# A change to a kernel

A Trainium2 kernel in raw Bass. Each change is traced through the code before it is run; then its result is given, and at the end why.

## The inputs

From the reference program:

~~~python
D_MODEL = 1024
BATCH = 1
SEQ = 256
DEPTH = 1
CHUNK = 64
D_RNN = 1024
RNN_BLOCKS = 16
RNN_BLOCK_DIM = D_RNN // RNN_BLOCKS
CONV_WIDTH = 4
LRU_C = 8.0
N_HEADS = 16
N_KV_HEADS = 4
HEAD_DIM = 64
D_ATTN = N_HEADS * HEAD_DIM
D_KV = N_KV_HEADS * HEAD_DIM
IDX_HEADS = 8
IDX_DIM = 64
TOPK_MAX = 256
D_FF = 4 * D_MODEL
N_BRANCHES = 2
EPS = 1e-6
SPLITS = (D_RNN, D_RNN, D_ATTN, D_KV, D_KV, IDX_HEADS * IDX_DIM, IDX_DIM, IDX_HEADS, N_BRANCHES * D_MODEL)
D_IN = D_RNN + D_RNN + D_ATTN + D_KV + D_KV + IDX_HEADS * IDX_DIM + IDX_DIM + IDX_HEADS + N_BRANCHES * D_MODEL
ATTN_HEADS = 4
QK_DIM = 64
V_DIM = 2 * QK_DIM
ATTN_WIDTH = ATTN_HEADS * V_DIM
ROPE_DIM = QK_DIM // 4
ROPE_THETA = 500000.0
Q_BLOCK = 128
HYENA_WIDTH = D_MODEL // 2
HYENA_ORDER = 2
FILTER_BANDS = 16
FILTER_EMB = 2 * FILTER_BANDS + 1
FILTER_HIDDEN = 64
DECAY_TARGET = 1e-2
FAST_DECAY_PCT = 0.3
SLOW_DECAY_PCT = 1.5
Q_COLS = ATTN_HEADS * 2 * QK_DIM
K_COLS = ATTN_HEADS * 2 * QK_DIM
def setup_inputs(seed=0):
    out = dict(first_inputs(seed))
    for name, value in second_inputs(seed + 1).items():
        if name != "x":
            out[name + "_2"] = value
    return out
def setup_inputs(seed=0):
    import zlib
    import numpy as np
    out = dict(_drawn_inputs(seed))
    spreads = {}
    factors = {'norm1_w': 2.788,
     'rg_ba': 8.0,
     'rg_bx': 8.0,
     'q_norm_w': 8.0,
     'k_norm_w': 8.0,
     'idx_k_norm_w': 3.891,
     'gate_b': 8.0,
     'norm2_w': 2.713,
     'norm1_g_2': 6.416,
     'short_conv_b_2': 8.0,
     'q_norm_g_2': 35.842,
     'k_norm_g_2': 42.098,
     'lambda_q1_2': 64.0,
     'lambda_k1_2': 32.542,
     'lambda_q2_2': 6.429,
     'lambda_k2_2': 200.0,
     'subln_g_2': 58.568,
     'filt_w1_2': 3.664,
     'filt_b1_2': 8.0,
     'filt_w2_2': 3.409,
     'filt_b2_2': 8.0,
     'filt_w3_2': 3.402,
     'filt_b3_2': 8.0,
     'filt_w_out_2': 3.257,
     'filt_freq_2': 8.0,
     'norm2_g_2': 23.841}
    for name, (base, spread) in spreads.items():
        noise = np.random.default_rng([zlib.crc32(name.encode()), seed]).standard_normal(out[name].shape)
        drawn = base * np.exp(spread * noise) if base else spread * noise
        out[name] = __import__('jax').numpy.asarray(drawn.astype(out[name].dtype))
    for name, factor in factors.items():
        out[name] = (out[name] * factor).astype(out[name].dtype)
    return out
~~~

## The kernel

This version passes the check below. Parts that the changes do not touch are left out, as marked.

~~~python
import math
from contextlib import ExitStack
import numpy as np
import concourse.bass as bass
from concourse import mybir
F32 = mybir.dt.float32
F32R = mybir.dt.float32r
ALU = mybir.AluOpType
ACT = mybir.ActivationFunctionType
AX = mybir.AxisListType
P = 128
T = 256
TT = T // P
D = 1024
KD = D // P
KV_HEADS, DH = 4, 64
# ... lines 17 to 23 left out
EXPERTS, CAP = 16, 32
GROUP = P // CAP
GROUPS = EXPERTS // GROUP
HY = 512
UNIT = 4096
RING = 2
PIECE = 4
# ... lines 31 to 37 left out
for _n, _w in (("norm1", 8), ("conv_w", 32), ("conv_b", 8), ("ba", 8), ("bx", 8), ("lam", 8), ("gate_b", 16),
               ("norm2", 8), ("norm1_2", 8), ("norm2_2", 8)):
# ... lines 40 to 47 left out
def constants():
# ... lines 49 to 87 left out
    parts = [("ident", np.eye(P)), ("mean_d", np.full((P, P), 1 / D)), ("mean_64", half),
# ... lines 89 to 91 left out
             ("decay", tiles(decay)), ("iota", np.tile(np.arange(CAP), (P, EXPERTS)))]
    cols, at = {}, 0
    for name, a in parts:
        cols[name] = (at, a.shape[1])
        at += a.shape[1]
    return np.ascontiguousarray(np.concatenate([a for _, a in parts], 1).astype(np.float32)), cols
def two_layers(nc, I, table, cols, out):
    with ExitStack() as ctx:
        sems = {}
        def S(name):
            if name not in sems:
                sems[name] = ctx.enter_context(nc.semaphore(name.replace(" ", "_")))
            return sems[name]
        def sb(name, shape):
            t = ctx.enter_context(nc.sbuf_tensor(name, shape, F32))
            return t[tuple(slice(None) for _ in shape)]
# ... lines 108 to 122 left out
        small = sb("small", [P, 256])
# ... lines 124 to 129 left out
        bank = [ctx.enter_context(nc.psum_tensor(f"bank{b}", [P, 512], F32)) for b in range(8)]
        emptied = [S(f"bank{b} emptied") for b in range(8)]
# ... lines 132 to 134 left out
        def V(name, k=0):
            return vec[:, VEC[name] + k:VEC[name] + k + 1]
        def area(at, *shape):
            n = int(np.prod(shape))
            v = arena[:, at:at + n]
# ... lines 140 to 144 left out
        at = {}
# ... lines 146 to 149 left out
        ident, mean_d, mean_64, mean_128 = C("ident"), C("mean_d"), C("mean_64"), C("mean_128")
# ... lines 151 to 153 left out
        far = C("far").rearrange("p (q k) -> p q k", q=2)
        row0 = C("row0")
        eps = small[:, 0:1]
        mx = small[:, 8:12]
        nmx = small[:, 12:16]
        rsum = small[:, 20:24]
        lru_c = small[:, 24:32]
        lw = [small[:, 32 + 8 * i:40 + 8 * i] for i in range(6)]
        iw = small[:, 80:96]
        lam = small[:, 96:104]
# ... lines 164 to 169 stand in the diff
        decay_a = area(0, 8, T)
        xc = area(2080, 8, T)
        ra = area(4128, 8, T)
        ri = area(6176, 8, T)
        gate = area(8224, 8, T)
        qT = area(10272, 8, T)
        yatt = qT
        kpad = area(12320, KV_HEADS, 2, T)
        merged = area(12320, 8, T)
        vtok = area(14368, 2, T)
# ... lines 180 to 220 left out
        x2 = area(4096, 2, D)
        un = area(6144, 2, D)
        h2T = area(8192, 8, T)
        eo = area(8192, D)
# ... lines 225 to 230 left out
        pick = area(11584, 2, (GROUPS + 1) * P)
        pickw = area(12864, 2, GROUPS * P)
        spreadT = area(13888, GROUPS, T)
        spread = area(14912, T)
        xg = area(15168, 8, P)
        hs = area(16192, D)
        hh = area(17216, D)
        hhT = area(18240, 8, P)
        def hidbuf(l):
            return hid3 if l == 2 else farg[0:64, 2 + l, :]
        w_in, w_in_2 = I["w_in"][0], I["w_in_2"][0]
# ... lines 242 to 246 left out
        for w in (I["w_o_attn"][0], I["w_o_rnn"][0], I["w_out"][0]):
            units += [cols512(w, 0), cols512(w, 512)]
        FF_IN = len(units)
        FF_OUT = FF_IN + 8
        units += [cols512(I["w_ff_in"][0], 512 * c) for c in range(8)]
        units += [I["w_ff_out"][0][:, P * c:P * c + P].rearrange("(k p) c -> p k c", p=P) for c in range(8)]
        L2 = len(units)
        for c in (HY2, HY2 + 512, HY2 + 1024, Q2, K2, V2, G2, G2 + 512, G2 + 1024, G2 + 1536):
            units.append(cols512(w_in_2, c))
        for w in (I["w_branch_hyena_2"][0], I["w_branch_attn_2"][0]):
            units.append(w.rearrange("(k p) c -> p k c", p=P))
# ... lines 258 to 263 stand in the diff
                    parts_room[:, UNIT:2 * UNIT], area(0, UNIT)]
        MOE_RING = len(moe_room)
        loaded = [S(f"ring slot {s} loaded") for s in range(RING)]
# ... lines 267 to 273 stand in the diff
        def piece_of(n, p):
            if FF_OUT <= n < L2:
                return slot_view(n, 32)[:, PIECE * (p % UNIT_PIECES):PIECE * (p % UNIT_PIECES) + PIECE, :]
            t, q = (p % UNIT_PIECES) // 2, p % 2
            return slot_view(n, 8)[:, PIECE * q:PIECE * q + PIECE, t * P:t * P + P]
        def rows(ap):
            return ap.rearrange("(r c) -> r c", c=P)
        vec_loads = []
        for name, key in (("norm1", "norm1_w"), ("conv_b", "conv_b"), ("ba", "rg_ba"), ("bx", "rg_bx"), ("lam", "rg_lambda"),
                          ("norm2", "norm2_w"), ("norm1_2", "norm1_g_2"), ("norm2_2", "norm2_g_2"),
                          ("sconv_b", "short_conv_b_2")):
            vec_loads.append((name, rows(I[key][0])))
        for name, key in (("conv_w", "conv_w"), ("gate_b", "gate_b"), ("sconv_w", "short_conv_w_2")):
            vec_loads.append((name, I[key][0].rearrange("j (r c) -> (j r) c", c=P)))
        for name, key in (("qn", "q_norm_w"), ("kn", "k_norm_w"), ("ikn", "idx_k_norm_w"), ("qn2", "q_norm_g_2"),
                          ("kn2", "k_norm_g_2"), ("fb1", "filt_b1_2"), ("fb2", "filt_b2_2"), ("fb3", "filt_b3_2"),
                          ("freq", "filt_freq_2")):
            vec_loads.append((name, I[key]))
        vec_loads.append(("subln", I["subln_g_2"]))
        vec_loads = ([v for v in vec_loads if VEC[v[0]] < ROWS_A], [v for v in vec_loads if VEC[v[0]] >= ROWS_A])
        block = ctx.enter_context(nc.Block())
        use = [0] * 8
        bank_of, dense_at, used_at = {}, {}, {}
        seq = {"bank": 0, "dense": 0}
# ... lines 298 to 310 left out
        @block.tensor
        def _(pe):
            def take(b, job):
# ... lines 314 to 317 left out
                return bank[b]
# ... lines 319 to 321 left out
            def mm(o, l, r, first=True, last=True):
                return nc.tensor.matmul(o, lhsT=l, rhs=r, start=first, stop=last)
            def slot_ready(n):
# ... lines 325 to 327 left out
                pe.wait_ge(loaded[n % RING], 16 * (n // RING + 1))
            def dense_bank(job):
                b = seq["bank"] % 4
                seq["bank"] += 1
                return take(b, job)
            def dense_done(ins, job):
                seq["dense"] += 1
                dense_at[job] = ("dense", seq["dense"])
                used_at[job[0]] = ("dense", seq["dense"])
                ins.then_inc(S("dense"), 1)
            def dense(n, h, src, nk=8):
# ... lines 339 to 342 left out
                for t in range(2):
                    for k in range(nk):
                        c = (2 * h + t) * P
                        last = mm(ps[:, t * T:t * T + T], w[:, k, c:c + P], src[:, k, :], k == 0, k == nk - 1)
                dense_done(last, (n, h))
            def dense_split(n, h, h_set):
                ps = dense_bank((n, h))
                for t in range(2):
                    for q in range(KD // PIECE):
                        p = first_piece[(n, h)] + 2 * t + q
                        pe.wait_ge(S("pieces split"), p + 1)
                        for k in range(PIECE):
                            kk = PIECE * q + k
                            if t == 0:
                                pe.wait_ge(S("h split"), KD * h_set + kk + 1)
                            for m, (a, b) in enumerate(((0, 0), (0, 1), (1, 0))):
                                last = mm(ps[:, t * T:t * T + T], w_part[a][:, p % PIECES, k, :], h_part[b][:, kk, :],
                                          kk == 0 and m == 0, kk == KD - 1 and m == 2)
# ... lines 361 to 363 left out
            def token_major(n, h, t, src, lo, hi):
                w = slot_view(n, 8)
                ps = bank[bank_of[(n, h)][0]]
                o = ps[:, t * T:t * T + hi - lo] if hi - lo == T else ps[:, :]
                for k in range(KD):
                    last = mm(o, src[:, k, t * P:t * P + P], w[:, k, lo:hi], k == 0, k == KD - 1)
                return last
            def norm_stats(n):
                ps = take(5, ("stats", n))
                for k in range(KD):
                    pe.wait_ge(S("squares"), n * KD + k + 1)
                    last = mm(ps[:, 0:T], mean_d, hT[:, k, :], k == 0, k == KD - 1)
                last.then_inc(S("norm stats"), 1)
            def head_stats(i, n=512):
                ps = take(7, ("heads", i))
                pe.wait_ge(S("head squares"), i + 1)
                mm(ps[:, 0:n], mean_64, sqr[:, i % 2, 0:n]).then_inc(S("head stats"), 1)
            pe.wait_ge(S("tables loaded"), 16)
            pe.wait_ge(S("x loaded"), 16)
            for b in range(4):
                ps = take(4 + b, ("x", b))
                for k in (2 * b, 2 * b + 1):
                    for t in range(TT):
                        c = (k % 2) * T + t * P
                        last = nc.tensor.transpose(ps[:, c:c + P], xtok[:, t, k * P:k * P + P], ident)
                last.then_inc(S("x turned"), 1)
            def turn_vectors(s, n):
                if s == 0:
                    pe.wait_ge(S("vectors 0 loaded"), 16 * len(vec_loads[0]))
                else:
                    pe.wait_ge(S("vectors 1 loaded"), 16 * len(vec_loads[1][0::2]))
                    pe.wait_ge(S("vectors 1 loaded by pool"), 16 * len(vec_loads[1][1::2]))
                ps = take(7 * s, ("vec", s))
                nc.tensor.transpose(ps[:, 0:n], vrows[0:n, s, :], ident[0:n, 0:n]).then_inc(S(f"vectors {s} turned"), 1)
            turn_vectors(0, ROWS_A)
            def filter_layer(l):
                if l == 0:
                    pe.wait_ge(S("filter loaded"), 48)
                    w, src = fw[0:33, 0, :], C("emb")[0:33, :]
                else:
                    pe.wait_ge(S("filter hidden"), l)
                    w, src = fw[0:64, l, :], hidbuf(l - 1)
                ps = take(6, ("filter", l))
                mm(ps[0:64, 0:T], w, src).then_inc(S("filter layer"), 1)
            norm_stats(0)
            pe.wait_ge(S("normed"), KD)
            dense(0, 0, hT)
# ... lines 411 to 416 left out
            pe.wait_ge(S("indexer weights loaded"), 16)
# ... lines 418 to 433 left out
            def index_scores(a):
# ... lines 435 to 440 left out
                mm(ps[:, 0:2 * keys], iqT[:, t, q * P:q * P + P], ikpad[:, :, 0:keys]).then_inc(S("index scores"), 1)
# ... lines 442 to 492 left out
            for k in range(KD):
                pe.wait_ge(S("conv"), k + 1)
                if k == 0:
                    pe.wait_ge(S("block weights loaded"), 64)
                ps = take(4 + k % 4, ("rg", k))
                mm(ps[:, 0:T], wa[:, k, :], xc[:, k, :])
                mm(ps[:, T:2 * T], wx[:, k, :], xc[:, k, :]).then_inc(S("rg"), 1)
# ... lines 500 to 504 left out
            def filters(o):
                for jt in range(2):
                    for d in range(2):
                        ps = take(4 + 2 * jt + d, ("filter out", o, jt, d))
                        c = o * 1024 + d * 512
                        mm(ps[:, :], hid3[0:64, jt * P:jt * P + P], fwo[0:64, c:c + 512]).then_inc(S("filter out"), 1)
            def spectrum(o):
                pe.wait_ge(S("filter halves"), 2 * (o + 1))
                for m in range(5):
                    ps = take((4, 6, 7)[m % 3], ("spec", o, m))
                    src = fdif if m in (2, 3) else fsum
# ... lines 516 to 522 left out
            pe.wait_ge(S("filter out loaded"), 32)
# ... lines 524 to 529 left out
            pe.wait_ge(S("late tables loaded"), 16)
# ... lines 531 to 538 left out
            with pe.Fori(0, 4, 1) as i:
                for j in range(4):
                    pe.wait_ge(emptied[j], i + ub[j])
                    for t in range(2):
                        for q in range(KD // PIECE):
                            p = 4 * j + 2 * t + q
                            pe.wait_ge(S("pieces split"), i * 16 + (FF_PIECES + p + 1))
                            for k in range(PIECE):
                                kk = PIECE * q + k
                                if p < 2:
                                    pe.wait_ge(S("h split"), 3 * KD + kk + 1)
# ... lines 550 to 556 left out
            with pe.Fori(0, 4, 1) as i:
                for c in range(2):
                    pe.wait_ge(emptied[c], i + ub[c])
                    for q in range(UNIT_PIECES):
# ... lines 561 to 563 left out
                        for k in range(PIECE):
                            kk = PIECE * q + k
# ... lines 566 to 576 left out
            def rope(i):
                wait_taken((L2 + 3 + i // 2, i % 2))
                ps = take(7, ("rope", i))
                mm(ps[:, :], C("perm"), rot).then_inc(S("rotated"), 1)
            def turn_hy(w):
                pe.wait_ge(S("short conv"), 4 * w + 4)
                for t in range(TT):
                    ps = take(4 + t, ("hy turn", w, t))
                    for k in range(4):
                        last = nc.tensor.transpose(ps[:, k * P:k * P + P], hyc[:, 4 * w + k, t * P:t * P + P], ident)
                    last.then_inc(S("hy turned"), 1)
            def to_freq(o, banks):
# ... lines 589 to 593 left out
                for m in range(2):
                    for part in range(2):
                        ps = take(banks[m][part], ("freq", o, m, part))
                        for t in range(TT):
                            c = part * T + m * P
                            last = mm(ps[:, :], fwd[:, t, c:c + P], ztok[:, t, :], t == 0, t == 1)
                        last.then_inc(S("freq"), 1)
            def to_time(o, banks):
                pe.wait_ge(S("products"), 2 * (o + 1))
                for t in range(2):
                    ps = take(banks[t], ("hy time", o, t))
                    if o == 0:
                        for m in range(4):
                            last = mm(ps[:, :], inv[:, m, t * P:t * P + P], ya[:, m, :], m == 0, m == 3)
                    else:
                        for c in range(2):
                            for m in range(4):
                                cc = (2 * t + c) * P
                                last = mm(ps[:, c * T:c * T + T], ya[:, m, cc:cc + P], inv[:, m, :], m == 0, m == 3)
                    last.then_inc(S("hy time"), 1)
            dense(L2 + 3, 0, hT)
            head_stats(6)
            turn_hy(0)
            dense(L2 + 3, 1, hT)
# ... lines 618 to 620 left out
            dense(L2 + 4, 0, hT)
# ... lines 622 to 624 left out
            dense(L2 + 4, 1, hT)
# ... lines 626 to 634 left out
            def att2_scores(a):
# ... lines 636 to 638 left out
                mm(ps[:, :], q2[:, h, q * P:q * P + P], kpad2[:, h, :, :]).then_inc(S("att2 scores"), 1)
            def att2_turn(a):
                pe.wait_ge(S("probs2"), a + 1)
                ps = take(5, ("turn2", a))
                for kt in range(TT):
                    last = nc.tensor.transpose(ps[:, kt * P:kt * P + P], prob2[:, 0, kt * P:kt * P + P], ident)
                last.then_inc(S("probs2 turned"), 1)
            def att2_out(h):
# ... lines 647 to 650 left out
                for kt in range(TT):
                    last = mm(ps[:, 0:T], v2[:, kt, h * P:h * P + P], aT[:, kt, :], kt == 0, kt == 1)
                last.then_inc(S("att2 out"), 1)
            def sub_stats(h):
                pe.wait_ge(S("out2 squares"), h + 1)
                ps = dense_bank(("sub", h))
                mm(ps[:, 0:T], mean_128, sqr[:, 0, 0:T]).then_inc(S("sub stats"), 1)
# ... lines 658 to 671 left out
            for h in range(4):
                dense(L2 + 10, h, hyo, 4)
            for h in range(4):
                wait_taken(("out2", h))
            for h in range(4):
                dense(L2 + 11, h, att, 4)
            for t in range(TT):
                for h in range(2):
                    ps = take(4 + 2 * t + h, ("x2", t, h))
                    for k in range(4):
                        last = nc.tensor.transpose(ps[:, k * P:k * P + P], xT[:, 4 * h + k, t * P:t * P + P], ident)
                    last.then_inc(S("x2 turned"), 1)
            pe.wait_ge(S("merged2"), 4)
            def turn_un(t):
                pe.wait_ge(S("un ready"), t + 1)
                for i in range(2):
                    ps = take(4 + 2 * t + i, ("un", t, i))
                    for k in range(4):
                        last = nc.tensor.transpose(ps[:, k * P:k * P + P], un[:, t, (4 * i + k) * P:(4 * i + k + 1) * P], ident)
                    last.then_inc(S("un turned"), 1)
            def logits(t):
                for i in range(2):
                    wait_taken(("un", t, i))
                for k in range(KD):
                    last = mm(bank[4][:, t * EXPERTS:(t + 1) * EXPERTS], h2T[:, k, t * P:t * P + P], router[:, k, :],
# ... lines 697 to 706 left out
            pe.wait_ge(S("router loaded"), 16)
# ... lines 708 to 714 left out
            for t in range(TT):
                last = nc.tensor.transpose(ps[0:EXPERTS, t * P:t * P + P], aff[:, t, :], ident)
# ... lines 717 to 719 left out
            for t in range(TT):
                last = nc.tensor.transpose(ps[:, t * EXPERTS:(t + 1) * EXPERTS], rank[0:EXPERTS, t * P:t * P + P],
                                           ident[0:EXPERTS, 0:EXPERTS])
            last.then_inc(S("slots"), 1)
            def gather(g):
                for b in (6, 7):
                    if g is None:
                        take(b, ("gathered", b))
                    else:
                        pe.wait_ge(emptied[b], g + ug[b])
                    at_g = slice(0, P) if g is None else bass.ds(g * P + P, P)
# ... lines 731 to 737 stand in the diff
            gather(None)
            pe.wait_ge(S("weights picked"), 2)
            for g in range(GROUPS):
                ps = take(4 + g % 2, ("spread", g))
                for t in range(TT):
                    last = nc.tensor.transpose(ps[:, t * P:t * P + P], pickw[:, t, g * P:g * P + P], ident)
                last.then_inc(S("spread turned"), 1)
            ug = list(use)
            base = seq["dense"]
            at["moe"] = (base, ug)
            with pe.Fori(0, GROUPS, 1) as g:
                def unit_ready(u):
                    pe.wait_ge(moe_loaded[u % MOE_RING], g * (16 * MOE_UNITS // MOE_RING) + 16 * (u // MOE_RING + 1))
                for b in (6, 7):
# ... lines 752 to 784 stand in the diff
                    for t in range(TT):
                        b = 2 * h + t
                        pe.wait_ge(emptied[b], g * 2 + (ug[b] + 1))
                        mm(bank[b][:, :], spread[:, t * P:t * P + P], eo[:, 512 * h:512 * h + 512])\
                            .then_inc(S("summed"), 1)
        def load_rows(engine, name, src, by=""):
            s = int(VEC[name] >= ROWS_A)
            r, (n, w) = VEC[name] - s * ROWS_A, src.shape
            dst = vrows[r:r + n, s, :]
            if w == DH:
                src, dst = src.unsqueeze(1).broadcast_to([1, 2, DH]), pair(dst)
            engine.dma_start(dst, src).then_inc(S(f"vectors {s} loaded{by}"), 16)
        @block.sync
        def _(sp):
            sp.dma_start(xtok, I["x"][0].rearrange("(t p) c -> p t c", p=P)).then_inc(S("x loaded"), 16)
            first = cols["perm"][0]
            sp.dma_start(cst[:, 0:first], table[:, 0:first]).then_inc(S("tables loaded"), 16)
            for name, src in vec_loads[0][0::2]:
                load_rows(sp, name, src)
            for name, src in vec_loads[1][0::2]:
                load_rows(sp, name, src)
            sp.wait_ge(S("vectors 0 loaded"), 16 * len(vec_loads[0]))
# ... lines 807 to 810 left out
            for n in range(MOE):
                if n >= RING:
                    counter, count = dense_at[(L2 + 9, 1)] if n in last_loaded else slot_used(n - RING)
                    sp.wait_ge(S(counter), count)
                sp.dma_start(slot_view(n, units[n].shape[1]), units[n])\
                    .then_inc(last_loaded[n] if n in last_loaded else loaded[n % RING], 16)
                if n == 0:
                    sp.dma_start(ikiw, w_in[:, IK1:IK1 + 72].rearrange("(k p) c -> p k c", p=P))\
                        .then_inc(S("indexer weights loaded"), 16)
                    sp.dma_start(fw[0:33, 0, :], I["filt_w1_2"][0]).then_inc(S("filter loaded"), 16)
                    sp.dma_start(fw[0:64, 1, :], I["filt_w2_2"][0]).then_inc(S("filter loaded"), 16)
                    sp.dma_start(fw[0:64, 2, :], I["filt_w3_2"][0]).then_inc(S("filter loaded"), 16)
                if n == 3:
# ... lines 824 to 847 stand in the diff
                    sp.wait_ge(emptied[b], at["moe"][1][b] + 2 * GROUPS)
                    sp.dma_start(out[0, t * P:t * P + P, 512 * h:512 * h + 512], x2[:, t, 512 * h:512 * h + 512])\
                        .then_inc(S("stored"), 16)
            sp.wait_ge(S("stored"), 64)
        @block.scalar
        def _(act):
            A = nc.scalar.activation
            linked = [0]
            def link(ins):
                linked[0] += 1
# ... lines 858 to 863 left out
            def ps(job):
                return bank[bank_of[job][0]]
            for name, src in vec_loads[0][1::2]:
                load_rows(act, name, src)
            for b in (1, 3):
                act.wait_ge(S("x turned"), b + 1)
                empty(A(xT[:, 2 * b:2 * b + 2, :], pair(bank[4 + b][:, :]), ACT.Copy), ("x", b))
            act.wait_ge(S("constants set"), 1)
            def squares(n, ahead=None):
                for k in range(KD):
# ... lines 874 to 879 left out
                    else:
                        act.wait_ge(emptied[k % 2], at["ff out"][k % 2] + 1 + k // 2)
# ... lines 882 to 892 left out
            def head_square(i, src, n=512):
                if i >= 2:
                    act.wait_ge(S("head stats"), i - 1)
                A(sqr[:, i % 2, 0:n], src, ACT.Square).then_inc(S("head squares"), 1)
            def half(n, h):
# ... lines 898 to 901 left out
                elif n == 0:
                    empty(A(vtok, pair(p[:, :]), ACT.Copy), (n, h))
                elif n == 1:
                    empty(A(iqT[:, 2 * h:2 * h + 2, :], pair(p[:, :]), ACT.Copy), (n, h))
# ... lines 906 to 908 left out
                elif n in (4, 5):
# ... lines 910 to 912 left out
                    empty(A(rnn[:, k:k + 2, 4:T + 4], pair(p[:, :]), ACT.Copy), (n, h))
                elif n in (6, 7):
                    k = 4 * (n - 6) + 2 * h
                    empty(A(gate[:, k:k + 2, :], pair(p[:, :]), ACT.Copy), (n, h))
                elif n in (8, 9, 10, 11):
# ... lines 918 to 921 left out
                    empty(A(dst, pair(p[:, :]), ACT.Copy), (n, h))
            def round_piece(i, p, first, start):
                n = first + p // UNIT_PIECES
                if p % UNIT_PIECES == 0 or (isinstance(i, int) and p % HALF_PIECES == 0):
                    act.wait_ge(loaded[n % RING], i * 16 + 16 * (n // RING + 1))
                if start + p >= PIECES:
                    act.wait_ge(S("pieces used"), i * 16 + (start + p - PIECES + 1))
                A(w_part[0][:, p % PIECES], piece_of(n, p), ACT.Copy).then_inc(S("pieces rounded"), 1)
# ... lines 930 to 933 left out
            def round_next(pieces, first, start):
                for p in range(pieces):
                    round_piece(0, p, first, start)
            def round_h(src, counter, counts):
                for k in range(KD):
                    act.wait_ge(S(counter), counts[k])
                    A(h_part[0][:, k, :], src[:, k, :], ACT.Copy).then_inc(S("h rounded"), 1)
# ... lines 941 to 943 left out
            root_of(("stats", 0), T, "norm stats", 1)
# ... lines 945 to 958 left out
            for g in range(KV_HEADS):
                for side in range(2):
                    A(kpad[64 * side:64 * side + 64, g, side, :],
                      knorm[64 * (g % 2):64 * (g % 2) + 64, (g // 2) * T:(g // 2) * T + T], ACT.Copy)\
# ... lines 963 to 988 left out
            for a in range(8):
# ... lines 990 to 1006 left out
                A(xc[:, a, :], rnn[:, a, 1:T + 1], ACT.Identity, scale=V("conv_w", a), bias=V("conv_b", a))\
                    .then_inc(S("first tap"), 1)
            for k in range(KD):
                act.wait_ge(S("rg"), k + 1)
                p = ps(("rg", k))
                A(ra[:, k, :], p[:, 0:T], ACT.Sigmoid, bias=V("ba", k))
                empty(A(ri[:, k, :], p[:, T:2 * T], ACT.Sigmoid, bias=V("bx", k)), ("rg", k))
            act.wait_ge(S("conv"), 8)
            act.wait_ge(S("decay rate"), 2)
            for k in range(KD):
                wait_taken(("rg", k))
                A(decay_a[:, k, :], ra[:, k, :], ACT.Exp, scale=lru_c[:, k:k + 1])
                A(ra[:, k, :], ra[:, k, :], ACT.Tanh, scale=lw[5][:, k:k + 1]).then_inc(S("decays"), 1)
# ... lines 1020 to 1023 left out
            for h in range(2):
                act.wait_ge(S("one less squares"), h + 1)
                A(xc[:, 4 * h:4 * h + 4, :], xc[:, 4 * h:4 * h + 4, :], ACT.Sqrt).then_inc(S("input scale"), 1)
            def take_spectrum(o):
                for m in range(5):
                    act.wait_ge(S("spectrum"), 5 * o + m + 1)
                    if m < 4:
                        ins = A(spec[:, o, m, :], ps(("spec", o, m))[:, :], ACT.Copy)
                    else:
                        wait_taken(("spec", o, 2))
                        ins = A(spec[0:1, o, 2, :], ps(("spec", o, 4))[0:1, :], ACT.Copy)
                    empty(ins, ("spec", o, m))
            for n, gates, c in ((10, gates_a, 8), (8, gates_r, 0)):
                for j in range(4):
                    wait_taken((n + j // 2, j % 2))
                for k in range(KD):
                    ins = A(gates[:, k, :], gates[:, k, :], ACT.Sigmoid, bias=V("gate_b", c + k))
                ins.then_inc(S("first gates opened"), 1)
# ... lines 1042 to 1052 left out
            root_of(("stats", 1), T, "norm stats", 2)
# ... lines 1054 to 1056 left out
            def ff_bank(i, j, to):
# ... lines 1058 to 1062 left out
                A(relu2[:, j % 2, :], bank[j][:, :], ACT.Relu).then_inc(emptied[j], 1)
                act.wait_ge(emptied[j], i + (at["ff in"][j] + 1))
                A(f_part[0][:, bass.ds(i * 8 + 2 * j, 2), :], pair(relu2[:, j % 2, :]), ACT.Square)\
                    .then_inc(S("hidden rounded"), 1)
            with act.Fori(0, 3, 1) as i:
# ... lines 1068 to 1071 left out
            with act.Fori(0, 3, 1) as i:
# ... lines 1073 to 1077 left out
            root_of(("stats", 2), T, "norm stats", 3)
            round_h(hT, "normed", [2 * KD + k + 1 for k in range(KD)])
            def hy_half(j):
# ... lines 1081 to 1083 left out
                empty(A(hyraw[:, 2 * j:2 * j + 2, 1:T + 1], pair(ps((n, h))[:, :]), ACT.Copy), (n, h))
                wait_taken((n, h))
                for k in (2 * j, 2 * j + 1):
                    A(hyc[:, k, :], hyraw[:, k, 0:T], ACT.Identity, scale=V("sconv_w", k), bias=V("sconv_b", k))\
# ... lines 1088 to 1098 left out
            for t in range(TT):
                act.wait_ge(S("hy turned"), t + 1)
                empty(A(ztok[:, t, :], ps(("hy turn", 0, t))[:, :], ACT.Copy), ("hy turn", 0, t))
            qk_half(1)
            for t in range(TT):
                act.wait_ge(S("hy turned"), 2 + t + 1)
                empty(A(g1tok[:, t, :], ps(("hy turn", 1, t))[:, :], ACT.Copy), ("hy turn", 1, t))
            qk_half(2)
            qk_half(3)
            for t in range(TT):
                act.wait_ge(*done((L2 + 5, t)))
                empty(A(v2[:, t, :], ps((L2 + 5, t))[:, :], ACT.Copy), (L2 + 5, t))
            round_half(LATE + 14)
            for a in range(8):
                h, q = a // 2, a % 2
                act.wait_ge(S("maxima2"), a + 1)
                for m in range(2):
                    ins = A(prob2[:, m, :], ps(("att2", a))[:, m * T:m * T + T], ACT.Exp, bias=nmx[:, m:m + 1],
                            scale=SC1, accum_out=rsum[:, m:m + 1])
# ... lines 1118 to 1123 left out
                empty(A(dst, pair(ps((n, hh_))[:, :]), ACT.Copy), (n, hh_))
# ... lines 1125 to 1127 left out
                empty(A(aT[:, :, q * P:q * P + P], pair(ps(("turn2", a))[:, 0:T]), ACT.Copy), ("turn2", a))
# ... lines 1129 to 1139 left out
            for t in range(TT):
                for n in range(2):
                    wait_taken((L2 + 12 + n, t))
                link(A(un[:, t, :], x2[:, t, :], ACT.Square, accum_out=rowsq[:, t:t + 1]))
                A(rowsq[:, 2 + t:3 + t], rowsq[:, t:t + 1], ACT.Sqrt, scale=1.0 / D, bias=eps).then_inc(S("row roots"), 1)
                act.wait_ge(S("un turned"), 2 * t + 1)
                for k in range(4):
                    ins = A(h2T[:, k, t * P:t * P + P], ps(("un", t, 0))[:, k * P:k * P + P], ACT.Copy, scale=V("norm2_2", k))
                empty(ins, ("un", t, 0))
            act.wait_ge(S("maxima2"), 9)
            for t in range(TT):
                ins = A(aff[:, t, :], ps("logits")[:, t * EXPERTS:(t + 1) * EXPERTS], ACT.Exp, bias=nmx[:, t:t + 1],
                        accum_out=rsum[:, t:t + 1])
# ... lines 1153 to 1161 stand in the diff
                act.wait_ge(S("spread turned"), g + 1)
                empty(A(spreadT[:, g, :], ps(("spread", g))[:, 0:T], ACT.Copy), ("spread", g))
# ... lines 1164 to 1177 stand in the diff
        def _(dve):
            X = nc.vector
            linked = [0]
            def link(ins):
                linked[0] += 1
                ins.then_inc(S("dve link"), 1)
                dve.wait_ge(S("dve link"), linked[0])
            def empty(ins, job):
                ins.then_inc(emptied[bank_of[job][0]], 1)
            def wait_taken(job):
                dve.wait_ge(emptied[bank_of[job][0]], bank_of[job][1])
            def ps(job):
                return bank[bank_of[job][0]]
            for b in (0, 2):
                dve.wait_ge(S("x turned"), b + 1)
                empty(X.tensor_copy(xT[:, 2 * b:2 * b + 2, :], pair(bank[4 + b][:, :])), ("x", b))
# ... lines 1194 to 1220 left out
            def norm(n, name):
                invert(T, ("stats", n))
                for k in range(KD):
                    X.scalar_tensor_tensor(hT[:, k, :], xT[:, k, :], V(name, k), rstd[:, 0:T], ALU.mult, ALU.mult)\
                        .then_inc(S("normed"), 1)
            def filter_argument(l):
# ... lines 1227 to 1233 left out
                empty(X.tensor_scalar(t, ps(("filter", l))[0:64, 0:T], V(f"fb{l + 1}")[0:64], V("freq")[0:64], ALU.add, ALU.mult),
# ... lines 1235 to 1241 left out
            def rest_of_piece(i, p, first, start):
                n = first + p // UNIT_PIECES
# ... lines 1244 to 1250 left out
            def rest_of_next(pieces, first, start):
                for p in range(pieces):
                    rest_of_piece(0, p, first, start)
            def rest_of_h(src, h_set, k):
                dve.wait_ge(S("h rounded"), KD * h_set + k + 1)
                X.tensor_tensor(h_part[1][:, k, :], src[:, k, :], h_part[0][:, k, :].bitcast(F32), ALU.subtract)\
                    .then_inc(S("h split"), 1)
            norm(0, "norm1")
# ... lines 1259 to 1264 left out
            empty(X.scalar_tensor_tensor(knorm, ps((0, 0))[:, :], V("kn"), rstd[:, :], ALU.mult, ALU.mult), (0, 0))
# ... lines 1266 to 1270 left out
            for h in range(2):
                sl = slice(64 * h, 64 * h + 64)
                ins = X.scalar_tensor_tensor(ikpad[sl, h, :], ps("ik")[sl, 0:T], V("ikn")[sl], rstd[sl, 0:T],
# ... lines 1274 to 1278 left out
            def index_sum(a):
# ... lines 1280 to 1282 left out
                for i in range(2):
                    w = iw[:, 8 * q + 2 * t + i:8 * q + 2 * t + i + 1]
                    src = far if t == 0 and i == 0 else score
                    ins = X.scalar_tensor_tensor(score[:, q, 0:keys], relu[:, a % 2, i * keys:(i + 1) * keys], w,
                                                 src[:, q, 0:keys], ALU.mult, ALU.add)
# ... lines 1288 to 1301 left out
            def q_norm(n, h):
# ... lines 1303 to 1305 left out
                empty(X.scalar_tensor_tensor(qT[:, k:k + 2, :], pair(ps((n, h))[:, :]), V("qn"), pair(rstd[:, :]),
# ... lines 1307 to 1319 left out
            for a in range(8):
# ... lines 1321 to 1348 left out
                dve.wait_ge(S("first tap"), a + 1)
# ... lines 1350 to 1372 left out
            for h in range(2):
                sl = slice(4 * h, 4 * h + 4)
                dve.wait_ge(S("input scale"), h + 1)
# ... lines 1376 to 1381 left out
            def filter_window(o, jt):
# ... lines 1383 to 1387 left out
                if jt == 0:
                    dve.wait_ge(S("filter out loaded"), 32)
# ... lines 1390 to 1398 left out
            dve.wait_ge(S("first gates opened"), 2)
# ... lines 1400 to 1408 left out
            dve.wait_ge(S("late tables loaded"), 16)
# ... lines 1410 to 1431 left out
            dve.wait_ge(S("lambdas loaded"), 64)
# ... lines 1433 to 1437 left out
            def ff_bank(i, j, to):
# ... lines 1439 to 1442 left out
                dve.wait_ge(emptied[j], i + (at["ff in"][j] + 1))
# ... lines 1444 to 1455 left out
            def ff_out_tile(i, c, to):
# ... lines 1457 to 1462 left out
                X.tensor_tensor(xk, bank[c][:, 0:T].unsqueeze(1), xk, ALU.add).then_inc(emptied[c], 1)
# ... lines 1464 to 1592 left out
            def norm_tokens(t):
                dve.wait_ge(S("row roots"), t + 1)
                link(X.reciprocal(rowsq[:, 2 + t:3 + t], rowsq[:, 2 + t:3 + t]))
                X.tensor_scalar(un[:, t, :], x2[:, t, :], rowsq[:, 2 + t:3 + t], None, ALU.mult).then_inc(S("un ready"), 1)
            def weigh_turned(t):
                dve.wait_ge(S("un turned"), 2 * t + 2)
                for k in range(4):
                    ins = X.tensor_scalar(h2T[:, 4 + k, t * P:t * P + P], ps(("un", t, 1))[:, k * P:k * P + P],
                                          V("norm2_2", 4 + k), None, ALU.mult)
                empty(ins, ("un", t, 1))
# ... lines 1603 to 1618 left out
            E = slice(0, EXPERTS)
# ... lines 1620 to 1622 left out
            for _r in range(CAP // 8):
# ... lines 1624 to 1633 left out
            wait_taken("slots")
            iota = C("iota").rearrange("p (e s) -> p e s", e=EXPERTS)
            for t in range(TT):
                o = pick[:, t, 0:GROUPS * P].rearrange("p (e s) -> p e s", e=EXPERTS)
                sl = slot[:, t * EXPERTS:(t + 1) * EXPERTS].unsqueeze(2).broadcast_to([P, EXPERTS, CAP])
                X.tensor_tensor(o, iota, sl, ALU.is_equal).then_inc(S("picked"), 1)
            for t in range(TT):
                o = pick[:, t, 0:GROUPS * P].rearrange("p (e s) -> p e s", e=EXPERTS)
                ow = pickw[:, t, :].rearrange("p (e s) -> p e s", e=EXPERTS)
                dve.wait_ge(S("picked"), t + 1)
                X.tensor_tensor(ow, o, aff[:, t, :].unsqueeze(2).broadcast_to([P, EXPERTS, CAP]), ALU.mult)\
# ... lines 1645 to 1653 stand in the diff
                for h in range(2):
                    dve.wait_ge(emptied[h], g * 2 + (ug[h] + 1))
                    X.tensor_tensor(hh[:, 512 * h:512 * h + 512], bank[2 + h][:, :], hs[:, 512 * h:512 * h + 512], ALU.mult)\
                        .then_inc(emptied[2 + h], 1)
                dve.wait_ge(S("gathered"), g * 2 + 3)
# ... lines 1659 to 1665 stand in the diff
                        b = 2 * h + t
                        dve.wait_ge(S("summed"), g * 4 + (b + 1))
                        xx = x2[:, t, 512 * h:512 * h + 512]
                        X.tensor_tensor(xx, bank[b][:, :], xx, ALU.add).then_inc(emptied[b], 1)
        @block.gpsimd
        def _(pool):
            G = nc.gpsimd
            for name, src in vec_loads[1][1::2]:
                load_rows(pool, name, src, " by pool")
            G.memset(eps, EPS).then_inc(S("constants set"), 1)
            G.memset(wa, 0.0).then_inc(S("block weights cleared"), 1)
            G.memset(wx, 0.0).then_inc(S("block weights cleared"), 1)
            pool.wait_ge(S("block weights cleared"), 2)
            for w, key in ((wa, "rg_wa"), (wx, "rg_wx")):
                src = I[key][0].rearrange("(t h) d e -> h d t e", h=2)
                for h in range(2):
                    pool.dma_start(w[64 * h:64 * h + 64, :, 64 * h:64 * h + 64], src[h]).then_inc(S("block weights loaded"), 16)
# ... lines 1683 to 1687 left out
            pool.dma_start(fwo[0:64, :], I["filt_w_out_2"][0]).then_inc(S("filter out loaded"), 16)
            pool.dma_start(skip[0:1, :, :], I["hyena_skip_2"]).then_inc(S("filter out loaded"), 16)
# ... lines 1690 to 1692 left out
            pool.wait_ge(S("un ready"), 2)
            G.memset(zero, 0.0)
            G.memset(pick[:, :, GROUPS * P:], 0.0).then_inc(S("pads set again"), 1)
def kernel(**inputs):
# ... lines 1697 to 1706 left out
    table = table if isinstance(table, bass.AP) else table.ap()
    out = nc.dram_tensor("out", (1, T, D), F32, kind="ExternalOutput").ap()
# ... lines 1709 to 1711 left out
~~~

## The check

Each version is built for the chip and then run in the instruction-level simulator with its race detector on. The run must end, and the outputs must be finite and agree with the reference within bounds. A version can fail by a data race, a semaphore race, a deadlock, NaN or inf, wrong values, a read of memory that it has not written, or a refusal by the build. The simulator fills memory that was never written with NaN and refuses most reads of bytes that still belong to an earlier tile. The race detector takes semaphore waits and drains, with what follows from them, as order. Queue order serves between TensorE's matmuls and transposes, except in the row-tile case below; on another engine it does not order a compute instruction's write after an earlier compute instruction's read, whatever the distance. It also counts as data races, when nothing orders them, two engines on one PSUM bank and 32-partition quadrant, reads included; two matmuls from different row tiles of one tiling mode into one bank and quadrant; and two Pool instructions in which different Q7 cores both read or both write the same 16 partitions, the cores being counted from each operand's start partition. A wait on an engine's compute instruction covers its earlier compute instructions. Most reads of SBUF or PSUM bytes last written under another tensor's name are refused, padding included.

## Change 1, to the kernel above

~~~diff
--- before.py
+++ after.py
@@ -164,6 +164,7 @@
         mx8 = small[:, 104:112]
         slot = small[:, 144:176]
         rowsq = small[:, 176:180]
+        expert_norm = small[:, 184:192]
         xtok = area(0, 2, D)
         vrows = area(2048, 2, P)
         rnn = area(0, 8, T + 4)
@@ -258,6 +259,9 @@
         units += [cols512(I["w_out_2"][0], 0), cols512(I["w_out_2"][0], 512)]
         MOE = len(units)
         MOE_UNITS = 3 * KD
+        RUN = 4
+        BLOCKS = MOE_UNITS // RUN
+        GATE_BLOCKS = 2 * KD // RUN
         decay_end = cols["decay"][0] + cols["decay"][1]
         moe_room = [cst[:, decay_end - UNIT:decay_end], ring[:, (L2 + 10) % RING, :], ring[:, (L2 + 11) % RING, :],
                     area(19968, UNIT), xh.rearrange("p k t -> p (k t)"), parts_room[:, 0:UNIT],
@@ -267,7 +271,13 @@
         last_loaded = {L2 + 12 + i: S(f"last unit {i} loaded") for i in range(2)}
         moe_loaded = [S(f"expert ring slot {s} loaded") for s in range(MOE_RING)]
         def moe_slot(u):
-            return moe_room[u % MOE_RING].rearrange("p (e c) -> p e c", e=GROUP)
+            return moe_room[u % MOE_RING].rearrange("p (e j c) -> p e j c", j=RUN, c=D)
+        def expert_rows(u, src):
+            v = u // (2 * RUN) if u < 2 * KD else (u - 2 * KD) // RUN
+            return src[:, P * RUN * v:P * RUN * (v + 1), :].rearrange("e (p j) c -> p e (j c)", j=RUN)
+        def spaced(k):
+            start = P * RUN * (k // RUN) + k % RUN
+            return slice(start, start + P * RUN, RUN) if RUN > 1 else slice(k * P, k * P + P)
         def slot_view(n, k):
             room = parts_room[:, (n - L2 - 12) * UNIT:(n - L2 - 11) * UNIT] if n in last_loaded else ring[:, n % RING, :]
             return room.rearrange("p (k c) -> p k c", k=k)
@@ -731,7 +741,7 @@
                     for k in range(4):
                         for t in range(TT):
                             kk = 4 * (b - 6) + k
-                            last = mm(bank[b][:, k * P:k * P + P], un[:, t, kk * P:kk * P + P], pick[:, t, at_g],
+                            last = mm(bank[b][:, k * P:k * P + P], un[:, t, spaced(kk)], pick[:, t, at_g],
                                       t == 0, t == 1)
                     last.then_inc(S("gathered"), 1)
             pe.wait_ge(S("picked"), 2)
@@ -752,33 +762,41 @@
                     pe.wait_ge(emptied[b], g + ug[b])
                 for b in range(4):
                     pe.wait_ge(emptied[b], g * 2 + ug[b])
-                for k in range(KD):
+                for q in range(KD // RUN):
                     for m in range(2):
-                        w = moe_slot(2 * k + m)
-                        unit_ready(2 * k + m)
+                        u = 2 * RUN * q + RUN * m
+                        for i in range(RUN):
+                            unit_ready(u + i)
                         for h in range(2):
-                            for e in range(GROUP):
-                                last = mm(bank[2 * m + h][CAP * e:CAP * e + CAP, :], xg[:, k, CAP * e:CAP * e + CAP],
-                                          w[:, e, 512 * h:512 * h + 512], k == 0, k == KD - 1)
-                            last.then_inc(S("dense"), 1)
+                            for j in range(RUN):
+                                k = RUN * q + j
+                                for e in range(GROUP):
+                                    w = moe_slot(u + e * RUN // GROUP)[:, e % (GROUP // RUN), j, 512 * h:512 * h + 512]
+                                    last = mm(bank[2 * m + h][CAP * e:CAP * e + CAP, :], xg[:, k, CAP * e:CAP * e + CAP], w,
+                                              k == 0, k == KD - 1)
+                        last.then_inc(S("expert block"), 1)
                 gather(g)
                 for b in range(2):
                     pe.wait_ge(emptied[4 + b], g * 2 + ug[4 + b])
                     pe.wait_ge(emptied[2 + b], g * 2 + (ug[2 + b] + 1))
                     for k in range(4):
                         kk = 4 * b + k
-                        last = nc.tensor.transpose(bank[4 + b][:, k * P:k * P + P], hh[:, kk * P:kk * P + P], ident)
+                        last = nc.tensor.transpose(bank[4 + b][:, k * P:k * P + P], hh[:, spaced(kk)], ident)
                     last.then_inc(S("hh turned"), 1)
                 for b in range(2):
                     pe.wait_ge(emptied[4 + b], g * 2 + (ug[4 + b] + 1))
-                for k in range(KD):
-                    w = moe_slot(2 * KD + k)
-                    unit_ready(2 * KD + k)
+                for q in range(KD // RUN):
+                    u = 2 * KD + RUN * q
+                    for i in range(RUN):
+                        unit_ready(u + i)
                     for h in range(2):
-                        for e in range(GROUP):
-                            last = mm(bank[4 + h][CAP * e:CAP * e + CAP, :], hhT[:, k, CAP * e:CAP * e + CAP],
-                                      w[:, e, 512 * h:512 * h + 512], k == 0, k == KD - 1)
-                        last.then_inc(S("dense"), 1)
+                        for j in range(RUN):
+                            k = RUN * q + j
+                            for e in range(GROUP):
+                                w = moe_slot(u + e * RUN // GROUP)[:, e % (GROUP // RUN), j, 512 * h:512 * h + 512]
+                                last = mm(bank[4 + h][CAP * e:CAP * e + CAP, :], hhT[:, k, CAP * e:CAP * e + CAP], w,
+                                          k == 0, k == KD - 1)
+                    last.then_inc(S("expert block"), 1)
                 pe.wait_ge(S("spread copied"), g + 1)
                 for h in range(2):
                     pe.wait_ge(emptied[4 + h], g * 2 + (ug[4 + h] + 2))
@@ -824,24 +842,37 @@
                     sp.dma_start(cst[:, first:], table[:, first:]).then_inc(S("late tables loaded"), 16)
                     sp.dma_start(router, I["w_router_2"][0].rearrange("(k p) c -> p k c", p=P))\
                         .then_inc(S("router loaded"), 16)
+                    sp.dma_start(expert_norm.rearrange("p (v j) -> p v j", j=RUN),
+                                 I["norm2_g_2"][0].rearrange("(v p j) -> p v j", p=P, j=RUN))\
+                        .then_inc(S("expert norm loaded"), 16)
                     for v, key in enumerate(("lambda_q1_2", "lambda_k1_2", "lambda_q2_2", "lambda_k2_2")):
                         sp.dma_start(lamv[:, v, :], I[key][0:1, :].broadcast_to([P, 64]))\
                             .then_inc(S("lambdas loaded"), 16)
-            base, _ = at["moe"]
             free = [("hy time", 4),
                     used_at[L2 + 10], used_at[L2 + 11],
                     ("merged2", 4),
                     ("x2 turned", 4),
                     used_at[L2 + 12], used_at[L2 + 13],
                     used_at[L2 + 13]]
-            with sp.Fori(0, GROUPS, 1) as g:
-                for u in range(MOE_UNITS):
-                    if u < MOE_RING:
-                        sp.wait_ge(S(free[u][0]), free[u][1])
-                    k, key = (u // 2, ("w_gate_2", "w_up_2")[u % 2]) if u < 2 * KD else (u - 2 * KD, "w_down_2")
-                    src = I[key][0, bass.ds(g * GROUP, GROUP), k * P:k * P + P, :].rearrange("e p c -> p e c")
-                    sp.wait_ge(S("dense"), g * (2 * MOE_UNITS) + (base + 2 * (u - MOE_RING) + 2))
-                    sp.dma_start(moe_slot(u), src).then_inc(moe_loaded[u % MOE_RING], 16)
+            def load_experts(first, u):
+                key = ("w_gate_2", "w_up_2")[(u // RUN) % 2] if u < 2 * KD else "w_down_2"
+                n = GROUP // RUN
+                src = I[key][0, bass.ds(first + n * (u % RUN), n), :, :]
+                sp.dma_start(moe_slot(u).rearrange("p e j c -> p e (j c)"), expert_rows(u, src))\
+                    .then_inc(moe_loaded[u % MOE_RING], 16)
+            for u in range(MOE_RING):
+                sp.wait_ge(S(free[u][0]), free[u][1])
+                load_experts(0, u)
+            with sp.Fori(0, GROUPS - 1, 1) as g:
+                for u in range(MOE_RING, MOE_UNITS):
+                    sp.wait_ge(S("expert block"), g * BLOCKS + ((u - MOE_RING) // RUN + 1))
+                    load_experts(g * GROUP, u)
+                for u in range(MOE_RING):
+                    sp.wait_ge(S("expert block"), g * BLOCKS + ((MOE_UNITS + u - MOE_RING) // RUN + 1))
+                    load_experts(g * GROUP + GROUP, u)
+            for u in range(MOE_RING, MOE_UNITS):
+                sp.wait_ge(S("expert block"), (GROUPS - 1) * BLOCKS + ((u - MOE_RING) // RUN + 1))
+                load_experts((GROUPS - 1) * GROUP, u)
             for h in range(2):
                 for t in range(TT):
                     b = 2 * h + t
@@ -1153,9 +1184,9 @@
             empty(ins, "logits")
             def take_gathered():
                 for k in range(4):
-                    ins = A(xg[:, 4 + k, :], bank[7][:, k * P:k * P + P], ACT.Copy, scale=V("norm2_2", 4 + k))
+                    ins = A(xg[:, 4 + k, :], bank[7][:, k * P:k * P + P], ACT.Copy, scale=expert_norm[:, 4 + k:5 + k])
                 ins.then_inc(emptied[7], 1)
-            base, ug = at["moe"]
+            act.wait_ge(S("expert norm loaded"), 16)
             act.wait_ge(S("gathered"), 2)
             take_gathered()
             for g in range(GROUPS):
@@ -1164,14 +1195,14 @@
             for g in range(GROUPS):
                 wait_taken(("spread", g))
             with act.Fori(0, GROUPS, 1) as g:
-                act.wait_ge(S("dense"), g * (2 * MOE_UNITS) + (base + 4 * KD))
+                act.wait_ge(S("expert block"), g * BLOCKS + GATE_BLOCKS)
                 for h in range(2):
                     A(hs[:, 512 * h:512 * h + 512], bank[h][:, :], ACT.Silu).then_inc(emptied[h], 1)
                 act.wait_ge(S("gathered"), g * 2 + 4)
                 take_gathered()
                 act.wait_ge(S("hh turned"), g * 2 + 1)
                 A(hhT[:, 0:4, :], bank[4][:, :].rearrange("p (k s) -> p k s", k=4), ACT.Copy).then_inc(emptied[4], 1)
-                act.wait_ge(S("dense"), g * (2 * MOE_UNITS) + (base + 2 * MOE_UNITS))
+                act.wait_ge(S("expert block"), g * BLOCKS + BLOCKS)
                 A(eo[:, 0:512], bank[4][:, :], ACT.Copy).then_inc(emptied[4], 1)
                 A(spread, spreadT[:, bass.ds(g, 1), :], ACT.Copy).then_inc(S("spread copied"), 1)
         @block.vector
@@ -1645,9 +1676,10 @@
                     .then_inc(S("weights picked"), 1)
             def take_gathered():
                 for k in range(4):
-                    ins = X.tensor_scalar(xg[:, k, :], bank[6][:, k * P:k * P + P], V("norm2_2", k), None, ALU.mult)
+                    ins = X.tensor_scalar(xg[:, k, :], bank[6][:, k * P:k * P + P], expert_norm[:, k:k + 1], None, ALU.mult)
                 ins.then_inc(emptied[6], 1)
-            base, ug = at["moe"]
+            ug = at["moe"][1]
+            dve.wait_ge(S("expert norm loaded"), 16)
             dve.wait_ge(S("gathered"), 1)
             take_gathered()
             with dve.Fori(0, GROUPS, 1) as g:
@@ -1659,7 +1691,7 @@
                 take_gathered()
                 dve.wait_ge(S("hh turned"), g * 2 + 2)
                 X.tensor_copy(hhT[:, 4:8, :], bank[5][:, :].rearrange("p (k s) -> p k s", k=4)).then_inc(emptied[5], 1)
-                dve.wait_ge(S("dense"), g * (2 * MOE_UNITS) + (base + 2 * MOE_UNITS))
+                dve.wait_ge(S("expert block"), g * BLOCKS + BLOCKS)
                 X.tensor_copy(eo[:, 512:1024], bank[5][:, :]).then_inc(emptied[5], 1)
                 for h in range(2):
                     for t in range(TT):
~~~

### Trace

1. Hunks in order.
- `expert_norm = small[:, 184:192]`: new columns of `small`.
- `RUN = 4`, `BLOCKS`, `GATE_BLOCKS`: constants.
- `moe_slot`, `expert_rows`, `spaced`: new views of ring slots, HBM weights and feature columns.
- `gather`: stationary `un[:, t, spaced(kk)]`, banks 6 and 7.
- Expert loop on TensorE: gate/up into banks 0-3, transposes into 4-5, down into 4-5; semaphore "expert block" replaces "dense".
- Sync: norm DMA at n == 3; expert loads split into prologue, a loop of 3 trips and an epilogue.
- ScalarE and VectorE: scales from `expert_norm`, waits on "expert norm loaded" and "expert block"; `base` dropped.

2. Constants. GROUP = 128 // 32 = 4, GROUPS = 4, KD = 8, MOE_UNITS = 24. BLOCKS = 6, GATE_BLOCKS = 4. `moe_room` lists cst, two ring slots, area(19968), xh, two parts_room halves and area(0): 8 slots, so MOE_RING = 8.

3. Slot shape. A slot has 4096 columns; "p (e j c)" with j=4, c=1024 gives e=1. In the load, n = GROUP // RUN = 1, so `src` is [1, 1024, 1024]. `expert_rows` takes rows 512v to 512v+512 and gives [128, 1, 4096], since (p j) with j=4 leaves p=128 and four rows of 1024 are contiguous. The destination becomes [128, 1, 4096]. The shapes agree, and 16 KiB per partition fills exactly one slot.

4. Do unit numbers match between loader and reader? Reader: u = 8q + 4m, expert e in unit u + e*4//4 = u + e, index e % 1 = 0. Loader: for u = 8q+4m+e, key index (u//4)%2 = m, v = u//8 = q, expert first + u%4 = e. For u=13: q=1, m=1, e=1, up weights, rows 512-1023. Down: u = 16+4q+e, v = (u-16)//4 = q, u%4 = e. Both agree.

5. Does the contraction order agree? Slot partition p, index j holds row 512q+4p+j. The stationary is xg[:, k] with k = 4q+j. `spaced(k)` starts at 512*(k//4)+k%4 with step 4, so partition p of the gathered tile is feature 512q+j+4p. That is the same row. For k=0: 0, 4, ..., 508; k=3: 3, ..., 511; k=4: 512, ..., 1020; k=7: 515, ..., 1023. Each feature occurs once. For hh the same slice precedes the transpose, so hhT[:, k] holds hidden 512q+4p+j, matching the down rows.

6. Is a slice out of bounds? For k=7 the stop is 515+512 = 1027 over 1024 columns; k=5 and 6 give 1025 and 1026. The last element named is 515+4*127 = 1023, so no address is outside the tensor if the stop is clamped as Python slices are. Whether the builder clamps or refuses is not printed. It stays a residual doubt and cannot carry a verdict.

7. Operand rules. The strided reads are along the free dimension with a step of 4 elements in SBUF; the partition comes from dim 0. The Trainium skill gives a speed cost for cachelines, no prohibition. Outputs remain 512 fp32 wide at most.

8. Norm weights. Source "(v p j) -> p v j" puts norm2_g_2[512v+4p+j] in column 4v+j. xg chunk k = 4v+j is scaled by column k in both `take_gathered` versions, ScalarE with 4+k for bank 7 and VectorE with k for bank 6. `norm2_g_2`[0] is one-dimensional of 1024, as `rows` already uses it. The per-partition fp32 operands are legal on both engines. The single DMA adds 16, and both readers wait for 16 before their first use. h2T still uses V("norm2_2") with contiguous chunks, and logits are unchanged.

9. Does columns 184:192 collide? The printed views end at 180 (`rowsq` 176:180). Lines 124 to 129 and others are left out; nothing printed overlaps.

10. PSUM groups. Bank 2m+h, partitions 32e to 32e+31: each expert owns one quadrant. Order for q=0, m=0, h=0: j=0 with start for e=0..3, then j=1, 2, 3; later q=1 with no start; stop at k=7. `first_mm` clears only the quadrant it writes, so experts do not disturb one another. Interleaving with other banks is harmless. All matmuls use 128 rows, hence one row tile and different column tiles. In down, banks 4 and 5 follow the same pattern.

11. Count of "expert block". The increment stands after the h loop inside m: two q times two m = 4. Down increments once per q: 2. Six per trip. The increment sits on the last matmul of h=1; matmuls complete in program order, so it covers the h=0 ones and all four units. Block b reads units 4b..4b+3.

12. Loader waits. Trip 0: u=8 waits 1 (block 0, units 0-3, slots 0-3); u=12 waits 2; u=16 waits 3; u=20 waits 4, units 12-15. Next group's u=0 waits (24-8)//4+1 = 5, which frees units 16-19 in slots 0-3; u=4 waits 6. Middle trip g=1: u=8 waits 7, u=0 waits 11. Epilogue: u=8 waits 18+1 = 19, u=20 waits 22. The groups loaded are g, then g+1, and finally 3. No wait needs a block that depends on its own load, so no cycle appears: block 0 needs only the prologue's first four units.

13. Loaded counts. Each slot gets 1 load in the prologue, 3 per loop trip, 2 in the epilogue: 12. TensorE waits g*48 + 16*(u//8+1): g=0,u=0 16; g=1,u=0 64, the fourth load of slot 0; g=3,u=23 144+48 = 192 = 12*16. Two loads never share a slot semaphore in flight, since the later one waits on a block whose matmuls waited for the earlier.

14. The dropped "dense" waits for the first 8 units: they were base-14, base-12, ..., base. Do the `free` waits cover them? The last jobs are L2+10 (4), L2+11 (4), L2+12 and L2+13 (2 each by the `wait_taken((L2+12+n, t))` keys), 12 after (L2+9, 1). The SP queue has already waited for the last units on `dense_at[(L2+9, 1)]`, a "pieces used" count on a matmul that TensorE issues after the "dense" increment to base-12, above base-14. Then used_at[L2+10] gives base-8, L2+11 gives base-4 and L2+13 gives base; the sync queue carries earlier waits forward. u=5 needed base-4, already met; u=6 needed base-2 and waits for base. Nothing is lost.

15. Consumer waits. ScalarE waits g*6+4, after all gate and up blocks; VectorE reads banks 2-3 after `emptied[h]`, incremented by the Silu that followed that wait. eo copies wait g*6+6, both halves of down done. xg rewriting waits on "gathered", issued after the gate blocks. Bank waits on `emptied` keep their numbers, and each bank is emptied as often as before.

16. Names. ScalarE's loop uses no `ug`; VectorE rebinds `ug = at["moe"][1]`; the final store uses `at["moe"][1][b]`. No printed "dense" wait follows `base`. Static `bass.ds(0 + i, 1)` in the prologue keeps the expert axis as the dynamic one does.

17. Weighing. No fault follows. The riskiest new access is the prologue's overwrite of shared rooms without the dense waits, closed by `sp.wait_ge(S(free[u][0]), free[u][1])` with the earlier waits on that queue. The doubts left are the slice stop above 1024 and unseen uses of `small`. The forecast is that the version passes.

Verdict before the run: it passes the check (chance of passing: 85 in 100).

### Result

The version was refused by the build.

~~~text
IndexError: slice (Some(513), Some(1025), Some(4)) for dimension 2 is out of range [0, 1024] for [128, 2, 1024]
  line 1741, in kernel: two_layers(nc, aps, table, cols, out)
  line 321, in two_layers: @block.tensor
  line 748, in _: gather(None)
  line 744, in gather: last = mm(bank[b][:, k * P:k * P + P], un[:, t, spaced(kk)], pick[:, t, at_g],
~~~

## Trying a fix

Step 6 found this fault and left it as a doubt: the builder refuses rather than clamps. In `gather(None)`, `spaced(5)` starts at 513 and stops at 513 + 512 = 1025, past the 1024 columns of `un`. The stop must be one past the last named column, `start + (P - 1) * RUN + 1`; `hh[:, spaced(kk)]` shares the helper.

~~~diff
--- before.py
+++ after.py
@@ -278,5 +278,5 @@
         def spaced(k):
             start = P * RUN * (k // RUN) + k % RUN
-            return slice(start, start + P * RUN, RUN) if RUN > 1 else slice(k * P, k * P + P)
+            return slice(start, start + (P - 1) * RUN + 1, RUN)
         def slot_view(n, k):
             room = parts_room[:, (n - L2 - 12) * UNIT:(n - L2 - 11) * UNIT] if n in last_loaded else ring[:, n % RING, :]
~~~

For k = 7 the stop becomes 515 + 508 + 1 = 1024, and for k = 5 it is 1022, so every slice stays in range and still names 128 columns, as (509 + 3) // 4 = 128. Both users of the helper are mended, and no count or address changes. The build stopped at its first gather, so later lines remain untried: the four-dimensional slot views, the norm load of single elements and the new loader loop. Unseen uses of `small` also weigh a little. Chance of passing: 82 in 100.

The patched version passed the check.

The run confirms that the patched version builds and passes; it was not run on a chip. The patch cures the fault for the check and gives up nothing: the same 128 columns are named, and with RUN at 1 the slice equals the dropped branch. "The stop must be one past the last named column" is too strict, since 1024 serves kk 5 to 7. "Norm load of single elements" is false: `p=P, j=RUN` gives runs of four.

## Why change 1 failed

The deciding rule comes from the message: the builder range-checks the written stop of a slice and does not clamp it, even when the last element selected lies inside. A stop of exactly 1024 is within that range, so kk 4 was accepted and kk 5 was the first refused.

Before the change both users sliced `kk * P:kk * P + P`, whose largest stop is 1024. That kept these lines in range.

On a chip. The build refuses this version, so no program exists and nothing reaches a chip.

The trace in hindsight. Step 6 went wrong in its closing. It computed the right stops, then wrote that "no address is outside the tensor if the stop is clamped as Python slices are" and that the doubt "cannot carry a verdict". Clamping is the habit of Python lists. These operands are access patterns, and the trace had no line showing that they clamp.

The printed code showed the risk: `start + P * RUN` passes 1024 whenever `k // RUN` is 1 and `k % RUN` is not 0, while `un` is `area(6144, 2, D)` with D = 1024. The printed code does not state the builder's rule; that comes from the message.

Step 5 counted only the selected elements, which is correct for the layout but does not test the stop. Step 17 then listed the stop as a leftover doubt and forecast a pass. The patched version changes only the stop and passes, so no second fault showed behind this one.

To carry over. When a change adds a strided slice with a shifted start, compute the written stop for the last block and compare it with the dimension, as well as the last element selected. In this builder a stop past the end is refused even if every selected element lies inside.
